# A change to a kernel

A Trainium2 kernel in Tile. Each change is traced through the code before it is run; then its result is given, and at the end why.

## The inputs

From the reference program:

~~~python
D_MODEL = 1024
BATCH = 1
SEQ = 1024
DEPTH = 1
HGRN_WIDTH = D_MODEL
HGRN_HEADS = 8
HGRN_EXPAND = HGRN_WIDTH // HGRN_HEADS
HGRN_HEAD_V = HGRN_WIDTH // HGRN_HEADS
HGRN_FDIM = HGRN_HEADS * HGRN_EXPAND
GLA_HEADS = 4
GLA_KEY = D_MODEL // 2
GLA_VAL = D_MODEL
GLA_HEAD_K = GLA_KEY // GLA_HEADS
GLA_HEAD_V = GLA_VAL // GLA_HEADS
GLA_GATE_RANK = 16
GLA_GATE_TAU = 16.0
N_BRANCH = 2
CHUNK = 64
EPS = 1e-6
F_FLOOR = 1e-20
IN_SPLITS = (HGRN_FDIM, HGRN_FDIM, HGRN_WIDTH, HGRN_WIDTH,
             GLA_KEY, GLA_KEY, GLA_VAL, GLA_VAL,
             GLA_GATE_RANK,
             N_BRANCH * D_MODEL)
D_IN = sum(IN_SPLITS)
IN_OFFSETS = tuple(int(v) for v in np.cumsum(IN_SPLITS)[:-1])
kernel_name = "hybrid_hgrn2_gla_adaln"
_drawn_inputs = setup_inputs
def setup_inputs(seed: int = 0) -> dict:
    key = jax.random.key(seed)
    ks = jax.random.split(key, 16)
    f32 = jnp.float32
    nrm = lambda k, shape, s: jax.random.normal(k, shape, f32) * s
    return {
        "x": nrm(ks[0], (BATCH, SEQ, D_MODEL), 1.0),
        "c": nrm(ks[1], (BATCH, D_MODEL), 1.0),
        "ada_w": nrm(ks[2], (DEPTH, D_MODEL, 3 * D_MODEL), 0.5 * D_MODEL ** -0.5),
        "ada_b": nrm(ks[3], (DEPTH, 3 * D_MODEL), 0.01),
        "norm_w": 1.0 + nrm(ks[4], (DEPTH, D_MODEL), 0.02),
        "w_in": nrm(ks[5], (DEPTH, D_MODEL, D_IN), D_MODEL ** -0.5),
        "hgrn_lb_logits": nrm(ks[6], (DEPTH, HGRN_FDIM), 0.5),
        "hgrn_norm_w": 1.0 + nrm(ks[7], (DEPTH, HGRN_WIDTH), 0.02),
        "gla_alpha_w": nrm(ks[8], (DEPTH, GLA_GATE_RANK, GLA_KEY), GLA_GATE_RANK ** -0.5),
        "gla_alpha_b": nrm(ks[9], (DEPTH, GLA_KEY), 0.1),
        "gla_norm_w": 1.0 + nrm(ks[10], (DEPTH, GLA_HEAD_V), 0.02),
        "w_branch": nrm(ks[11], (DEPTH, N_BRANCH, HGRN_WIDTH, D_MODEL), HGRN_WIDTH ** -0.5),
        "w_out": nrm(ks[12], (DEPTH, D_MODEL, D_MODEL), D_MODEL ** -0.5),
        "final_norm_w": 1.0 + nrm(ks[13], (D_MODEL,), 0.02),
    }
def setup_inputs(seed=0):
    import zlib
    import numpy as np
    out = dict(_drawn_inputs(seed))
    spreads = {}
    factors = {'ada_b': 8.0,
     'norm_w': 8.0,
     'hgrn_norm_w': 8.0,
     'gla_alpha_b': 8.0,
     'gla_norm_w': 8.0,
     'final_norm_w': 2.741}
    for name, (base, spread) in spreads.items():
        noise = np.random.default_rng([zlib.crc32(name.encode()), seed]).standard_normal(out[name].shape)
        drawn = base * np.exp(spread * noise) if base else spread * noise
        out[name] = __import__('jax').numpy.asarray(drawn.astype(out[name].dtype))
    for name, factor in factors.items():
        out[name] = (out[name] * factor).astype(out[name].dtype)
    return out
~~~

## The kernel

This version passes the check below. Parts that the changes do not touch are left out, as marked.

~~~python
from collections import deque
from contextlib import ExitStack
import concourse.bass as bass
import concourse.tile as tile
from concourse import mybir
from concourse.masks import make_identity
from concourse._compat import with_exitstack
# ... lines 8 to 13 stand in the diff
D = 1024
T = 1024
KT = D // P
NCH = T // P
EPS = 1e-6
F_FLOOR = 1e-20
TAU = 16.0
# ... lines 21 to 26 stand in the diff
        self.free_list = deque(range(n))
        self.owner = {}
        self.serial = 0
        self.low = n
    def get(self, shape, dtype=F32):
        if not self.free_list:
            self.dump()
        i = self.free_list.popleft()
        self.low = min(self.low, len(self.free_list))
        self.serial += 1
        t = self.pool.tile([P] + list(shape), dtype, tag=f"s{i}", name=f"b{self.serial}")
        import sys; self.owner[id(t)] = (i, t, f'{sys._getframe(1).f_code.co_name}:{sys._getframe(1).f_lineno}')
        return t
    def dump(self):
        import traceback, collections
        print(collections.Counter(w for _,_,w in self.owner.values()))
    def free(self, *tiles):
        for t in tiles:
            i, _, _ = self.owner.pop(id(t))
            self.free_list.append(i)
@with_exitstack
def hybrid_trunk_kernel(
    ctx: ExitStack,
    tc: tile.TileContext,
    x, c, ada_w, ada_b, norm_w, w_in, lb_logits, hgrn_norm_w,
    alpha_w, alpha_b, gla_norm_w, w_branch, w_out, final_norm_w,
    out,
):
    nc = tc.nc
    x2, o2 = x[0], out[0]
    w_in2 = w_in[0]
    cp = ctx.enter_context(tc.tile_pool(name="const", bufs=1))
    sp = ctx.enter_context(tc.tile_pool(name="slots", bufs=1))
    dp = ctx.enter_context(tc.tile_pool(name="dram", bufs=1, space=bass.MemoryType.DRAM))
    ps_d = ctx.enter_context(tc.tile_pool(name="ps_d", bufs=2, space=bass.MemoryType.PSUM))
    ps_s = ctx.enter_context(tc.tile_pool(name="ps_s", bufs=1, space=bass.MemoryType.PSUM))
    ps_m = ctx.enter_context(tc.tile_pool(name="ps_m", bufs=2, space=bass.MemoryType.PSUM))
    S = Slots(sp, N_SLOTS)
    cnt = [0]
    def dtile():
        cnt[0] += 1
        return ps_d.tile([P, T], F32, tag="d", name=f"pd{cnt[0]}")
    def mtile():
        cnt[0] += 1
        return ps_m.tile([P, 512], F32, tag="m", name=f"pm{cnt[0]}")
    sc_ps = ps_s.tile([P, T], F32, name="sc_ps")
    ident = cp.tile([P, P], F32, name="ident")
    make_identity(nc, ident)
    ones = cp.tile([P, P], F32, name="ones")
    nc.gpsimd.memset(ones, 1.0)
# ... lines 77 to 106 stand in the diff
    ssx = cp.tile([P, NCH], F32, name="ssx")
    rsx = cp.tile([P, NCH], F32, name="rsx")
    modv = cp.tile([P, 2, KT], F32, name="modv")
    amul = cp.tile([P, KT], F32, name="amul")
    def split(src, hi=None, lo=None):
        if hi is None:
            hi = S.get(list(src.shape[1:]), F32R)
            lo = S.get(list(src.shape[1:]), F32R)
        nc.scalar.copy(hi, src)
        nc.vector.tensor_sub(lo, src, hi.bitcast(F32))
        return hi, lo
# ... lines 118 to 142 stand in the diff
        nc.scalar.activation(b, b, AF.Identity, bias=modv[:, 0, d:d + 1], scale=amul[:, d:d + 1])
        split(b, h_hi[d][:, sl], h_lo[d][:, sl])
    def load_mod(d0, nd):
        kq = 4 // nd
        parts = []
        for kk in range(KT // kq):
            b = S.get([kq, 2, nd * P])
            for half in range(2):
                c0 = half * D + d0 * P
                nc.sync.dma_start(b[:, :, half, :], ada_w[0, kk * kq * P:(kk + 1) * kq * P, c0:c0 + nd * P].rearrange(
                    "(k p) f -> p k f", p=P))
            parts.append(b)
# ... lines 155 to 161 stand in the diff
                nc.vector.tensor_scalar_mul(acc, src, cs[:, k:k + 1])
            else:
                nc.vector.scalar_tensor_tensor(acc, src, cs[:, k:k + 1], acc, ALU.mult, ALU.add)
        pm = mtile()
        for half in range(2):
            for i in range(nd):
                o = pm[:, half * nd + i:half * nd + i + 1]
                for k in range(on_pe):
# ... lines 170 to 176 stand in the diff
                                       vec[:, R_NW + d0:R_NW + d0 + nd], ALU.add, ALU.mult)
    NG = 6
    wa_hi = [S.get([2, 512], F32R) for _ in range(4)]
    wa_lo = [S.get([2, 512], F32R) for _ in range(4)]
    wb_hi = [S.get([4, 256], F32R) for _ in range(2)]
    wb_lo = [S.get([4, 256], F32R) for _ in range(2)]
    def wg(part, k, f):
        wa, wb = ((wa_hi, wb_hi), (wa_lo, wb_lo))[part]
        if f < 4:
# ... lines 186 to 198 stand in the diff
    def qk_out(f, half, ps):
        dst = qk_t[f][:, half * 512:half * 512 + 512]
        if f < 4:
            nc.scalar.activation(dst, ps, AF.Copy, scale=P ** -0.5)
        else:
            nc.vector.tensor_copy(dst, ps)
    def make_ga(half):
        pg = mtile()
        nc.vector.memset(pg, 0.0)
        for r in range(2):
            for j in range(4):
                d = r * 4 + j
                nc.tensor.matmul(pg[32 * j:32 * j + 16, :], wga[:, d, :], hT[half, d // 2][:, d % 2, :],
                                 start=(r == 0), stop=(r == 1))
        nc.scalar.copy(ga4[:, half * 512:half * 512 + 512], pg)
# ... lines 214 to 241 stand in the diff
                                     start=(d == 0 and n == 0), stop=(d == KT - 1 and n == 2))
    ga4, aw4 = S.get([T]), S.get([512])
    nc.gpsimd.memset(aw4, 0.0)
    for j in range(4):
        nc.gpsimd.dma_start(aw4[32 * j:32 * j + 16, :], alpha_w[0])
    make_ga(0)
# ... lines 248 to 257 stand in the diff
            if f % 2 == 0:
                pd = dtile()
            ps = pd[:, (f % 2) * 512:(f % 2) * 512 + 512]
            for d in range(KT):
# ... lines 262 to 268 stand in the diff
    oml = cp.tile([P, 8], F32, name="oml")
# ... lines 270 to 275 stand in the diff
        nc.scalar.activation(lb, lb, AF.Exp)
        nc.vector.tensor_copy(lsm, lb)
        nc.vector.reciprocal(lsm, lsm)
        nc.vector.tensor_mul(lb, lb, lsm)
        nc.vector.tensor_sub(lb, lb, lb)
        nc.vector.tensor_scalar(lb, lb, 0.0, 1.0, ALU.max, ALU.min)
        nc.vector.tensor_scalar(oml, lb, -1.0, 1.0, ALU.mult, ALU.add)
    eye32 = cp.tile([P, 32], F32, name="eye32")
    nc.gpsimd.tensor_add(eye32, ident[:, 0:32], ident[:, 32:64])
    nc.gpsimd.tensor_add(eye32, eye32, ident[:, 64:96])
    nc.gpsimd.tensor_add(eye32, eye32, ident[:, 96:128])
# ... lines 287 to 293 left out
    for n in (1, 4):
        m = cp.tile([P, 8 // n, 6, n], F32, name=f"mask{n}")
# ... lines 296 to 300 left out
        masks[n] = m.bitcast(I32)
    m = cp.tile([P, 1, 16], F32, name="mask16")
    nc.gpsimd.memset(m, 1.0)
    band(m[0:32], 16, 32, 1, 0)
# ... lines 305 to 314 stand in the diff
        raw = S.get([KT, P])
        nc.sync.dma_start(raw[:, :, 0:w], src.rearrange("(k p) f -> p k f", p=P))
        return raw, w
    def split_feat(lw):
        raw, w = lw
        hi = S.get([KT, P], F32R)
        lo = S.get([KT, P], F32R)
        split(raw[:, :, 0:w], hi[:, :, 0:w], lo[:, :, 0:w])
        S.free(raw)
        return hi, lo
    def mm_feat(wt, rhs, ps, w=P):
        hi, lo = wt
        r_hi, r_lo = rhs
        for k in range(KT):
            n = 0
            for a, b in ((hi, r_hi), (hi, r_lo), (lo, r_hi)):
                for th in range(2):
                    nc.tensor.matmul(ps[0:w, th * 512:(th + 1) * 512], a[:, k, 0:w],
                                     b[k][:, th * 512:(th + 1) * 512],
                                     start=(k == 0 and n == 0), stop=(k == KT - 1 and n == 2))
                n += 1
            yield
    class Feat:
        raws, parts = 1, 2
        def __init__(self, src, rhs, done, w=P):
            self.src, self.rhs, self.done, self.w = src, rhs, done, w
        def load(self):
            self.lw = load_feat(self.src, self.w)
        def prep(self):
            self.wt = split_feat(self.lw)
        def run(self):
            ps = dtile()
            yield from mm_feat(self.wt, self.rhs(), ps, self.w)
            S.free(*self.wt)
            self.done(ps)
    class Vblk:
        raws, parts = 2, 4
        def __init__(self, col, done):
            self.col, self.done = col, done
        def load(self):
            self.raw = []
            for kk in range(2):
                b = S.get([4, 256])
                nc.sync.dma_start(b, w_in2[kk * 512:(kk + 1) * 512, self.col:self.col + 256].rearrange(
                    "(k p) f -> p k f", p=P))
                self.raw.append(b)
        def prep(self):
            self.wt = []
            for b in self.raw:
                hi = S.get([4, 256], F32R)
                lo = S.get([4, 256], F32R)
                split(b, hi, lo)
                self.wt.append((hi, lo))
                S.free(b)
        def run(self):
            v = [S.get([4, 256]) for _ in range(2)]
            for g in range(2):
                ps = dtile()
                for i in range(4):
                    t = g * 4 + i
                    for k in range(KT):
                        hi, lo = self.wt[k // 4]
                        lh, ll = h_hi[k][:, t * P:(t + 1) * P], h_lo[k][:, t * P:(t + 1) * P]
                        o = ps[:, i * 256:(i + 1) * 256]
                        nc.tensor.matmul(o, lh, hi[:, k % 4, :], start=(k == 0), stop=False)
                        nc.tensor.matmul(o, lh, lo[:, k % 4, :], start=False, stop=False)
                        nc.tensor.matmul(o, ll, hi[:, k % 4, :], start=False, stop=(k == KT - 1))
                        if k % 4 == 3:
                            yield
                nc.scalar.copy(v[g].rearrange("p a b -> p (a b)"), ps)
            for hi, lo in self.wt:
                S.free(hi, lo)
            self.done(v)
    rhs_h = lambda: (h_hi, h_lo)
    def attention(q, k, f, v, vo, V, post):
        nvh = V // P
# ... lines 391 to 449 left out
        for c0 in range(0, 1):
            for g in range(2):
                pg = px[:, g:16:2]
# ... lines 453 to 463 left out
        for n in (16, 32, 64):
# ... lines 465 to 486 left out
            nxt = tot[:, off:off + nb]
# ... lines 488 to 490 left out
            if n == 16:
                cpr(blk[:, :, 16:32], bc(masks[16], [NCH, 16]),
                    sc_ps[:, 512:640].rearrange("p (c t) -> p c t", c=NCH))
                for j in range(4):
                    nc.scalar.copy(scT[32 * j:32 * j + 32, :, 32 * j:32 * j + 32], blk[32 * j:32 * j + 32])
            elif n == 32:
                for hf in range(2):
                    nc.scalar.copy(scT[64 * hf:64 * hf + 32, :, 64 * hf + 32:64 * hf + 64],
                                   sc_ps[64 * hf:64 * hf + 32, 0:256].rearrange("p (c t) -> p c t", c=NCH))
            else:
                nc.scalar.copy(scT[0:64, :, 64:128], sc_ps[0:64, 512:1024].rearrange("p (c t) -> p c t", c=NCH))
            yield 2.5 if n == 16 else 2
        kT = S.get([NCH, P])
        for g in range(2):
            nt = 4 if g == 0 else 3
            pt = mtile()
            for i in range(nt):
                ch = g * 4 + i
                nc.tensor.transpose(pt[:, i * P:(i + 1) * P], k[:, ch * P:(ch + 1) * P], ident)
            nc.scalar.copy(kT[:, g * 4:g * 4 + nt, :].rearrange("p c s -> p (c s)"), pt[:, 0:nt * P])
        S.free(k)
        yield 1.5
        per = 512 // V
        spp = 1024 // V
        st = [S.get([1024]) for _ in range((7 + spp - 1) // spp)]
        def state(ch):
            return st[(ch - 1) // spp][:, ((ch - 1) % spp) * V:((ch - 1) % spp + 1) * V]
# ... lines 518 to 520 left out
        while ch < NCH - 1:
            g = min(per, NCH - 1 - ch)
            pu = mtile()
            for i in range(g):
                nc.tensor.matmul(pu[:, i * V:(i + 1) * V], kT[:, ch + i, :], vch(ch + i), start=True, stop=True)
            for i in range(g):
                u = pu[:, i * V:(i + 1) * V]
                if ch + i == 0:
                    nc.vector.tensor_copy(state(1), u)
                else:
                    nc.vector.scalar_tensor_tensor(state(ch + i + 1), state(ch + i), cur[:, ch + i:ch + i + 1], u,
                                                   ALU.mult, ALU.add)
# ... lines 533 to 540 stand in the diff
                    o = po[:, i * P:(i + 1) * P]
                    nc.tensor.matmul(o, vch(ch)[:, vh * P:(vh + 1) * P], scT[:, ch, :], start=True, stop=(ch == 0))
                    if ch:
                        nc.tensor.matmul(o, state(ch)[:, vh * P:(vh + 1) * P], q[:, ch * P:(ch + 1) * P],
                                         start=False, stop=True)
                post(vh, half, po)
                yield 1.5
        S.free(q, *st)
    class Stream:
        def __init__(self):
            self.jobs = []
            self.loaded = self.prepped = 0
            self.side = deque()
        def ahead(self, i, loads, preps):
# ... lines 555 to 567 stand in the diff
        def go(self, loads=2, preps=1):
            for i, job in enumerate(self.jobs):
                self.ahead(i, loads, 0)
                for u, _ in enumerate(job.run()):
                    if u == 3:
                        self.ahead(i, loads, preps)
                    self.weave(1)
            self.jobs_done()
        def weave(self, units):
# ... lines 577 to 580 left out
            while entry[1] <= 0:
                try:
                    entry[1] += next(entry[0])
# ... lines 584 to 586 left out
        def jobs_done(self):
            while self.side:
                for _ in self.side.popleft()[0]:
                    pass
    stream = Stream()
    J = stream.jobs
    y_g = [None] * 8
# ... lines 594 to 599 stand in the diff
                pz = mtile()
                nc.tensor.matmul(pz, aw4[:, h * P:(h + 1) * P], ga4[:, th * 512:(th + 1) * 512],
                                 start=True, stop=True)
                nc.scalar.activation(zb[:, th * 512:(th + 1) * 512], pz, AF.Identity,
                                     bias=vec[:, R_AB + h:R_AB + h + 1])
            nc.vector.tensor_scalar_min(m, zb, 0.0)
            nc.vector.scalar_tensor_tensor(zb, m, 2.0, zb, ALU.mult, ALU.subtract)
            nc.scalar.activation(zb, zb, AF.Exp)
            nc.scalar.activation(zb, zb, AF.Ln, bias=one_t)
            nc.vector.tensor_sub(m, m, zb)
# ... lines 610 to 617 stand in the diff
        def f(ps):
            s = S.get([T])
            nc.scalar.activation(s, ps, AF.Sigmoid)
# ... lines 621 to 623 left out
    def gla_attention(h):
        qk = g_state
        v = qk.pop(("v", h))
        g = {}
# ... lines 628 to 644 stand in the diff
            sl = slice(half * 512, half * 512 + 512)
            pn = mtile()
            nc.tensor.matmul(pn, ones, sq[0][:, sl], start=True, stop=True)
            nc.scalar.activation(rst[:, sl], pn, AF.Sqrt, bias=eps_t, scale=1.0 / 256)
        for half in range(4):
            sl = slice(half * 256, half * 256 + 256)
            nc.vector.reciprocal(rst[:, sl], rst[:, sl])
            for vh in range(2):
                nc.vector.tensor_mul(g[vh][:, sl], g[vh][:, sl], rst[:, sl])
            yield 1.5
        for vh in range(2):
            y_g[2 * h + vh] = g[vh]
        S.free(*sq.values())
    def gla_k_done(h):
        def f(ps):
            t = S.get([T])
# ... lines 661 to 665 left out
    def start_side(gen, wait=1):
        stream.side.append([gen, wait])
    class First:
        raws, parts = 0, 0
        def load(self):
            pass
        def prep(self):
            pass
        def run(self):
            pz = first_group()
            for i, _ in enumerate(pz):
                if i == 2:
                    make_ga(1)
                    start_side(alpha_side())
                yield
    J.append(First())
    for h in range(4):
        if h >= 2:
            J.append(Feat(col(C_GK + h * P), rhs_h, gla_k_done(h)))
        J.append(Feat(col(C_GZ + h * 256), rhs_h, silu_done(g_state, ("z", h, 0))))
        J.append(Feat(col(C_GZ + h * 256 + P), rhs_h, silu_done(g_state, ("z", h, 1))))
# ... lines 687 to 689 left out
        J.append(Vblk(C_GV + h * 256, v_done))
    gate1 = {}
    t1 = [None] * 8
    def mg_done(store, d):
        def f(ps):
            s = S.get([T])
# ... lines 696 to 698 left out
    def split_y(src, hi, lo):
        for i in range(8):
            if hi[i] is None and src[i] is not None:
                hi[i], lo[i] = split(src[i])
                S.free(src[i])
                src[i] = None
    def rhs_yg():
        while stream.side:
            for _ in stream.side.popleft()[0]:
                pass
# ... lines 709 to 711 left out
    t1_dram = dp.tile([KT - KEEP, P, T], F32, name="t1_dram")
    def ug_done(d):
        def f(ps):
            s = gate1.pop(d)
            nc.vector.tensor_mul(s, s, ps)
            if d >= KEEP:
                nc.gpsimd.dma_start(t1_dram[d - KEEP], s)
                S.free(s)
            else:
                t1[d] = s
# ... lines 722 to 734 stand in the diff
    ssq = [None]
    def hq_done(h):
        return silu_done(h_state, ("q", h))
    def hf_done(h):
        def fn(ps):
            f, k = S.get([T]), S.get([T])
            nc.scalar.activation(f, ps, AF.Sigmoid)
            nc.scalar.activation(k, ps, AF.Sigmoid, scale=-1.0)
            nc.vector.tensor_scalar(f, f, oml[:, h:h + 1], lb[:, h:h + 1], ALU.mult, ALU.add)
# ... lines 744 to 748 left out
    def hgrn_attention(h):
        st = h_state
        v = st[("v", h // 2)]
        y = [None]
# ... lines 753 to 767 stand in the diff
        else:
            nc.gpsimd.tensor_add(ssq[0], ssq[0], sq[0])
            S.free(sq[0])
    for h in range(8):
# ... lines 772 to 777 stand in the diff
        def z_done(ps, h=h):
            silu_done(h_state, ("z", h))(ps)
            start_side(hgrn_attention(h))
        J.append(Feat(col(C_HZ + h * P), rhs_h, z_done))
    gate0 = {}
    m_hi, m_lo = [None] * 8, [None] * 8
    mg32 = [None] * 8
    rst_h = [None]
    def rhs_yh():
        while stream.side:
            for _ in stream.side.popleft()[0]:
                pass
        split_y(y_h, yh_hi, yh_lo)
        if rst_h[0] is None:
            rst_h[0] = S.get([T])
            for half in range(2):
                sl = slice(half * 512, half * 512 + 512)
                pn = mtile()
                nc.tensor.matmul(pn, ones, ssq[0][:, sl], start=True, stop=True)
                nc.scalar.activation(rst_h[0][:, sl], pn, AF.Sqrt, bias=eps_t, scale=1.0 / D)
            for i in range(4):
                sl = slice(i * 256, i * 256 + 256)
                nc.vector.reciprocal(rst_h[0][:, sl], rst_h[0][:, sl])
            S.free(ssq[0])
        return yh_hi, yh_lo
    mg0_left = [8]
    def mg0_done(d):
        def f(ps):
            mg_done(gate0, d)(ps)
            mg0_left[0] -= 1
            if mg0_left[0] == 0:
                S.free(*h_hi, *h_lo)
        return f
    def uh_done(d):
        def f(ps):
            s = gate0.pop(d)
            if d + 1 >= KEEP and d + 1 < KT:
                t1[d + 1] = S.get([T])
# ... lines 816 to 819 left out
            S.free(t1[d])
            mg32[d] = s
            if mg0_left[0] == 0:
                split_y(mg32, m_hi, m_lo)
# ... lines 824 to 895 stand in the diff
def kernel(**inputs):
    import numpy as _np
    import concourse.bacc as _bacc
# ... lines 899 to 903 left out
    for name in _INS:
        a = _np.ascontiguousarray(inputs[name])
        arrays[f"in_{name}_dram"] = a
        args.append(nc.dram_tensor(f"in_{name}_dram", a.shape, _mybir.dt.from_np(a.dtype), kind="ExternalInput").ap())
    for i, (shape, dtype) in enumerate(_OUTS):
        dt = _mybir.dt.from_np(_np.dtype(dtype))
        args.append(nc.dram_tensor(f"out_{i}_dram", shape, dt, kind="ExternalOutput").ap())
# ... lines 911 to 915 left out
~~~

## The check

Each version is built for the chip and then run in the instruction-level simulator with its race detector on. The run must end, and the outputs must be finite and agree with the reference within bounds. A version can fail by a data race, a semaphore race, a deadlock, NaN or inf, wrong values, a read of memory that it has not written, or a refusal by the build. The simulator fills memory that was never written with NaN and refuses most reads of bytes that still belong to an earlier tile. Tile gives a tile its slot at its first write; tiles of one tag take their slots in the order in which the code first writes them, while other ready work may be reordered; a deadlock over slots is found when the kernel is built.

## Change 1, to the kernel above

~~~diff
--- before.py
+++ after.py
@@ -8,6 +8,7 @@
 F32 = mybir.dt.float32
 F32R = mybir.dt.float32r
 I32 = mybir.dt.int32
+BF16 = mybir.dt.bfloat16
 AF = mybir.ActivationFunctionType
 ALU = mybir.AluOpType
 P = 128
@@ -21,6 +22,7 @@
 C_HQ, C_HF, C_HI, C_HZ = 0, 1024, 2048, 3072
 C_GQ, C_GK, C_GV, C_GZ, C_GA, C_MG = 4096, 4608, 5120, 6144, 7168, 7184
 N_SLOTS = 46
+WARM = 30
 class Slots:
     def __init__(self, pool, n):
         self.pool = pool
@@ -77,30 +79,47 @@
     eps_t = cp.tile([P, 1], F32, name="eps_t")
     nc.gpsimd.memset(eps_t, EPS)
     one_t = ones[:, 0:1]
-    rows = cp.tile([64, P], F32, name="rows")
-    R_SH, R_SC, R_NW, R_LB, R_HN, R_AB, R_GN, R_C = 0, 8, 16, 24, 32, 40, 44, 46
-    nrow = 54
-    def row_load(r0, src, n):
-        nc.gpsimd.dma_start(rows[r0:r0 + n, :], src.rearrange("(r p) -> r p", p=P))
-    row_load(R_C, c[0], 8)
-    row_load(R_SH, ada_b[0, 0:2 * D], 16)
-    row_load(R_NW, norm_w[0], 8)
-    row_load(R_LB, lb_logits[0], 8)
-    row_load(R_HN, hgrn_norm_w[0], 8)
-    row_load(R_AB, alpha_b[0], 4)
-    row_load(R_GN, gla_norm_w[0], 2)
+    R_C, R_SH, R_SC, R_NW = 0, 8, 16, 24
+    R_LB, R_HN, R_AB, R_GN = 32, 40, 48, 52
+    rows_c = cp.tile([8, P], F32, name="rows_c")
+    rows_a = cp.tile([24, P], F32, name="rows_a")
+    rows_b = cp.tile([22, P], F32, name="rows_b")
+    vec = cp.tile([P, 54], F32, name="vec")
+    def row_load(eng, dst, src):
+        eng.dma_start(dst, src.rearrange("(r p) -> r p", p=P))
     def load_x(t):
         b = S.get([D])
         nc.sync.dma_start(b, x2[t * P:(t + 1) * P, :])
         return b
+    row_load(nc.sync, rows_c, c[0])
     x_t = [load_x(t) for t in range(4)]
-    pv = mtile()
-    nc.tensor.transpose(pv[:, 0:nrow], rows[0:nrow, :], ident[0:nrow, 0:nrow])
-    vec = cp.tile([P, nrow], F32, name="vec")
-    nc.vector.tensor_copy(vec, pv[:, 0:nrow])
+    row_load(nc.scalar, rows_a[0:16, :], ada_b[0, 0:2 * D])
+    row_load(nc.scalar, rows_a[16:24, :], norm_w[0])
+    row_load(nc.gpsimd, rows_b[0:8, :], lb_logits[0])
+    row_load(nc.gpsimd, rows_b[8:16, :], hgrn_norm_w[0])
+    row_load(nc.gpsimd, rows_b[16:20, :], alpha_b[0])
+    row_load(nc.gpsimd, rows_b[20:22, :], gla_norm_w[0])
+    def vec_rows(rows, n, at):
+        pv = mtile()
+        i = nc.tensor.transpose(pv[:, 0:n], rows, ident[0:n, 0:n])
+        nc.vector.tensor_copy(vec[:, at:at + n], pv[:, 0:n])
+        return i
+    order = ExitStack()
+    order.enter_context(tc.manual_schedule(engines={
+        mybir.EngineType.PE, mybir.EngineType.Activation, mybir.EngineType.DVE}))
+    wm = cp.tile([P, 512], BF16, name="wm")
+    nc.vector.memset(wm, 0.0)
+    vec_rows(rows_c, 8, R_C)
     cs = cp.tile([P, KT], F32, name="cs")
     nc.scalar.activation(cs, vec[:, R_C:R_C + 8], AF.Sigmoid)
+    warm = cp.tile([P, 1], F32, name="warm")
+    nc.scalar.activation(warm, cs[:, 0:1], AF.Sqrt)
     nc.vector.tensor_mul(cs, cs, vec[:, R_C:R_C + 8])
+    scT = cp.tile([P, NCH, P], F32, name="scT")
+    blk = cp.tile([P, NCH, 32], F32, name="blk")
+    xb = cp.tile([P, 32, 80], F32, name="xb")
+    scT_f = scT.rearrange("p c t -> p (c t)")
+    xb_f = xb.rearrange("p b c -> p (b c)")
     h_hi = [S.get([T], F32R) for _ in range(KT)]
     h_lo = [S.get([T], F32R) for _ in range(KT)]
     hT = {}
@@ -118,25 +137,29 @@
     def norm_x(half, xs):
         for i, xt in enumerate(xs):
             t = half * 4 + i
+            acc, r = ssx[:, t:t + 1], rsx[:, t:t + 1]
             junk = S.get([D])
-            nc.scalar.activation(junk, xt, AF.Square, accum_out=ssx[:, t:t + 1])
+            if i % 2:
+                nc.vector.scalar_tensor_tensor(junk, xt, 1.0, xt, ALU.mult, ALU.mult, accum_out=acc)
+            else:
+                nc.scalar.activation(junk, xt, AF.Square, accum_out=acc)
             S.free(junk)
-            nc.scalar.activation(rsx[:, t:t + 1], ssx[:, t:t + 1], AF.Sqrt, bias=eps_t, scale=1.0 / D)
-            nc.vector.reciprocal(rsx[:, t:t + 1], rsx[:, t:t + 1])
-            nc.vector.tensor_scalar_mul(xt, xt, rsx[:, t:t + 1])
-    def transpose_x(half, xs):
-        for d in range(KT):
-            if d % 2 == 0:
-                hT[half, d // 2] = S.get([2, 512])
-            pt = mtile() if half == 0 or d % 2 == 0 else mtile()
-            for i in range(4):
-                nc.tensor.transpose(pt[:, i * P:(i + 1) * P], xs[i][:, d * P:(d + 1) * P], ident)
-            dst = hT[half, d // 2][:, d % 2, :]
-            if d % 2:
-                nc.vector.tensor_copy(dst, pt)
-            else:
-                nc.scalar.copy(dst, pt)
-        S.free(*xs)
+            nc.scalar.activation(r, acc, AF.Sqrt, bias=eps_t, scale=1.0 / D)
+            nc.vector.reciprocal(r, r)
+            nc.vector.tensor_scalar_mul(xt, xt, r)
+    def transpose_x(half, xs, d):
+        if d % 2 == 0:
+            hT[half, d // 2] = S.get([2, 512])
+        pt = mtile()
+        for i in range(4):
+            nc.tensor.transpose(pt[:, i * P:(i + 1) * P], xs[i][:, d * P:(d + 1) * P], ident)
+        dst = hT[half, d // 2][:, d % 2, :]
+        if d % 2:
+            nc.vector.tensor_copy(dst, pt)
+        else:
+            nc.scalar.copy(dst, pt)
+        if d == KT - 1:
+            S.free(*xs)
     def make_h(half, d):
         b = hT[half, d // 2][:, d % 2, :]
         sl = slice(half * 512, half * 512 + 512)
@@ -155,7 +178,7 @@
         return parts
     def make_mod(d0, nd, parts, on_pe):
         kq = 4 // nd
-        acc = S.get([2, nd * P])
+        acc = scT_f[:, (d0 // 2 % 2) * 512:(d0 // 2 % 2) * 512 + 2 * nd * P].rearrange("p (a f) -> p a f", a=2)
         for k in range(on_pe, KT):
             src = parts[k // kq][:, k % kq]
             if k == on_pe:
@@ -170,7 +193,7 @@
                     nc.tensor.matmul(o, parts[k // kq][:, k % kq, half, i * P:(i + 1) * P], cs[:, k:k + 1],
                                      start=(k == 0), stop=False)
                 nc.tensor.matmul(o, acc[:, half, i * P:(i + 1) * P], one_t, start=(on_pe == 0), stop=True)
-        S.free(acc, *parts)
+        S.free(*parts)
         nc.vector.tensor_add(modv[:, :, d0:d0 + nd], pm[:, 0:2 * nd].rearrange("p (a b) -> p a b", a=2),
                              vec[:, R_SH:R_SH + 16].rearrange("p (a b) -> p a b", a=2)[:, :, d0:d0 + nd])
         nc.vector.scalar_tensor_tensor(amul[:, d0:d0 + nd], modv[:, 1, d0:d0 + nd], 1.0,
@@ -186,13 +209,12 @@
             return wa[k // 2][:, k % 2, f * P:(f + 1) * P]
         return wb[k // 4][:, k % 4, (f - 4) * P:(f - 3) * P]
     def load_wg(k):
-        raw = S.get([NG * P])
+        raw = xb_f[:, (k % 3) * 768:(k % 3) * 768 + 768]
         nc.sync.dma_start(raw, w_in[0, k * P:(k + 1) * P, C_GQ:C_GQ + NG * P])
         return raw
     def prep_wg(k, raw):
         split(raw[:, 0:512], wa_hi[k // 2][:, k % 2, :], wa_lo[k // 2][:, k % 2, :])
         split(raw[:, 512:768], wb_hi[k // 4][:, k % 4, :], wb_lo[k // 4][:, k % 4, :])
-        S.free(raw)
     g_state = {}
     wga = cp.tile([P, KT, 16], F32, name="wga")
     nc.gpsimd.dma_start(wga, w_in[0, :, C_GA:C_GA + 16].rearrange("(k p) f -> p k f", p=P))
@@ -214,28 +236,40 @@
         S.free(*[hT[half, i] for i in range(4)])
     blocks = [(0, 1), (1, 1), (2, 2), (4, 2), (6, 2)]
     mods, raws = {}, {}
-    def loads(bi):
-        d0, nd = blocks[bi]
-        mods[bi] = load_mod(d0, nd)
-        for k in range(d0, d0 + nd):
-            raws[k] = load_wg(k)
-    loads(0)
+    def load_mods(bi):
+        mods[bi] = load_mod(*blocks[bi])
+    def load_w(k):
+        raws[k] = load_wg(k)
+    for bi in range(3):
+        load_mods(bi)
+        load_w(bi)
     norm_x(0, x_t)
-    transpose_x(0, x_t)
+    vec_rows(rows_a, 24, R_SH)
+    order.close()
+    make_mod(0, 1, mods.pop(0), 4)
+    transpose_x(0, x_t, 0)
+    transpose_x(0, x_t, 1)
+    for i in range(WARM):
+        nc.tensor.matmul(sc_ps[:, 0:512], wm[:, 0:P], wm, start=True, stop=True)
     acc0 = [dtile(), dtile()]
     accs = [acc0[f // 2][:, (f % 2) * 512:(f % 2) * 512 + 512] for f in range(4)]
     accs += [sc_ps[:, 0:512], sc_ps[:, 512:1024]]
     for bi, (d0, nd) in enumerate(blocks):
-        if bi + 1 < len(blocks):
-            loads(bi + 1)
-        else:
-            x_t = [load_x(t) for t in range(4, 8)]
-        make_mod(d0, nd, mods.pop(bi), 4 if bi == 0 else 1)
+        if bi:
+            make_mod(d0, nd, mods.pop(bi), 0)
         for d in range(d0, d0 + nd):
             make_h(0, d)
             prep_wg(d, raws.pop(d))
+            if d + 3 < KT:
+                load_w(d + 3)
+            if d in (0, 2):
+                load_mods(3 + d // 2)
+            if d == 4:
+                x_t2 = [load_x(t) for t in range(4, 8)]
+            if d + 2 < KT:
+                transpose_x(0, x_t, d + 2)
             if d == KT - 1:
-                norm_x(1, x_t)
+                norm_x(1, x_t2)
             for f in range(NG):
                 for n, (a, b) in enumerate(((0, h_hi), (1, h_hi), (0, h_lo))):
                     nc.tensor.matmul(accs[f], wg(a, d, f), b[d][:, 0:512],
@@ -248,10 +282,9 @@
     qk_t = [S.get([T]) for _ in range(NG)]
     for f in range(NG):
         g_state[("q", f) if f < 4 else ("k", f - 4)] = qk_t[f]
-    transpose_x(1, x_t)
-    for f in range(NG):
         qk_out(f, 0, accs[f])
     for d in range(KT):
+        transpose_x(1, x_t2, d)
         make_h(1, d)
     def first_group():
         for f in range(NG):
@@ -262,7 +295,8 @@
                 for n, (a, b) in enumerate(((0, h_hi), (1, h_hi), (0, h_lo))):
                     nc.tensor.matmul(ps, wg(a, d, f), b[d][:, 512:1024],
                                      start=(d == 0 and n == 0), stop=(d == KT - 1 and n == 2))
-                yield
+                if d % 2:
+                    yield
             qk_out(f, 1, ps)
         S.free(*wa_hi, *wa_lo, *wb_hi, *wb_lo)
     lb = cp.tile([P, 8], F32, name="lb")
@@ -270,6 +304,7 @@
     lmx = cp.tile([P, 8], F32, name="lmx")
     lsm = cp.tile([P, 8], F32, name="lsm")
     def lower_bound():
+        tc.keep_in_program_order(vec_rows(rows_b, 22, R_LB))
         logit = vec[:, R_LB:R_LB + 8]
         nc.vector.tensor_copy(lmx, logit)
         nc.vector.tensor_sub(lb, logit, lmx)
@@ -305,10 +340,7 @@
     for qd in range(1, 4):
         nc.gpsimd.tensor_copy(m[32 * qd:32 * qd + 32], m[0:32])
     masks[16] = m.bitcast(I32)
-    scT = cp.tile([P, NCH, P], F32, name="scT")
     nc.gpsimd.memset(scT, 0.0)
-    blk = cp.tile([P, NCH, 32], F32, name="blk")
-    xb = cp.tile([P, 32, 80], F32, name="xb")
     tots = [cp.tile([P, 376], F32, name=f"tot{i}") for i in range(2)]
     head_no = [0]
     def load_feat(src, w=P):
@@ -533,8 +565,8 @@
             ch += g
             yield 1.5
         S.free(kT)
-        for half in range(2):
-            for vh in range(nvh):
+        for vh in range(nvh):
+            for half in range(2):
                 po = mtile()
                 for i in range(4):
                     ch = half * 4 + i
@@ -555,13 +587,13 @@
             room = lambda: len(S.free_list)
             while self.loaded < min(len(self.jobs), i + 1 + loads):
                 job = self.jobs[self.loaded]
-                if self.loaded > i and room() < job.raws + 1:
+                if self.loaded > i and room() < job.raws + 4:
                     break
                 job.load()
                 self.loaded += 1
             while self.prepped < min(self.loaded, i + 1 + preps):
                 job = self.jobs[self.prepped]
-                if self.prepped > i and room() < job.parts:
+                if self.prepped > i and room() < job.parts + 1:
                     break
                 job.prep()
                 self.prepped += 1
@@ -594,6 +626,7 @@
     yg_hi, yg_lo = [None] * 8, [None] * 8
     alphas = {}
     def alpha_side():
+        lower_bound()
         for h in range(4):
             zb, m = S.get([T]), S.get([T])
             for th in range(2):
@@ -610,8 +643,6 @@
             nc.scalar.activation(m, m, AF.Exp, scale=1.0 / TAU)
             S.free(zb)
             alphas[h] = m
-            if h == 0:
-                lower_bound()
             yield 4
         S.free(ga4, aw4)
     def silu_done(store, key):
@@ -628,17 +659,15 @@
         sq = {}
         def post(vh, half, po):
             if half == 0:
-                g[vh] = S.get([T])
+                g[vh] = qk.pop(("z", h, vh))
                 sq[vh] = S.get([T])
             sl = slice(half * 512, half * 512 + 512)
             nc.scalar.activation(sq[vh][:, sl], po, AF.Square)
             nc.vector.scalar_tensor_tensor(g[vh][:, sl], po, vec[:, R_GN + vh:R_GN + vh + 1],
-                                           qk[("z", h, vh)][:, sl], ALU.mult, ALU.mult)
+                                           g[vh][:, sl], ALU.mult, ALU.mult)
         yield from attention(qk.pop(("q", h)), qk.pop(("k", h)), alphas[h], v, 0, 256, post)
         S.free(*v)
         nc.gpsimd.tensor_add(sq[0], sq[0], sq[1])
-        for vh in range(2):
-            S.free(qk.pop(("z", h, vh)))
         yield 2.5
         rst = sq[1]
         for half in range(2):
@@ -722,13 +751,34 @@
             if d == 7:
                 S.free(*yg_hi, *yg_lo)
         return f
-    LOOK = 3
+    LOOK = 4
     for d in range(LOOK):
         J.append(Feat(col(C_MG + D + d * P), rhs_h, mg_done(gate1, d)))
     for d in range(8):
         J.append(Feat(w_branch[0, 1, :, d * P:(d + 1) * P], rhs_yg, ug_done(d)))
         if d + LOOK < 8:
             J.append(Feat(col(C_MG + D + (d + LOOK) * P), rhs_h, mg_done(gate1, d + LOOK)))
+    gate_b = [None]
+    def gate_side():
+        gacc, gbias = S.get([D]), S.get([D])
+        nc.sync.dma_start(gbias[0:1, :], ada_b[0:1, 2 * D:3 * D])
+        for k in range(KT):
+            b = S.get([D])
+            nc.sync.dma_start(b, ada_w[0, k * P:(k + 1) * P, 2 * D:3 * D])
+            if k == 0:
+                nc.vector.tensor_scalar_mul(gacc, b, cs[:, 0:1])
+            else:
+                nc.vector.scalar_tensor_tensor(gacc, b, cs[:, k:k + 1], gacc, ALU.mult, ALU.add)
+            S.free(b)
+            yield 1
+        gate_b[0] = S.get([D])
+        for half in range(2):
+            sl = slice(half * 512, half * 512 + 512)
+            pg = mtile()
+            nc.tensor.matmul(pg, ones, gacc[:, sl], start=True, stop=False)
+            nc.tensor.matmul(pg, ones[0:1, :], gbias[0:1, sl], start=False, stop=True)
+            nc.scalar.copy(gate_b[0][:, sl], pg)
+        S.free(gacc, gbias)
     h_state = {}
     y_h = [None] * 8
     yh_hi, yh_lo = [None] * 8, [None] * 8
@@ -753,15 +803,14 @@
         sq = [None]
         def post(vh, half, po):
             if half == 0:
-                y[0], sq[0] = S.get([T]), S.get([T])
+                y[0], sq[0] = st.pop(("z", h)), S.get([T])
             sl = slice(half * 512, half * 512 + 512)
             nc.scalar.activation(sq[0][:, sl], po, AF.Square)
             nc.vector.scalar_tensor_tensor(y[0][:, sl], po, vec[:, R_HN + h:R_HN + h + 1],
-                                           st[("z", h)][:, sl], ALU.mult, ALU.mult)
+                                           y[0][:, sl], ALU.mult, ALU.mult)
         yield from attention(st.pop(("q", h)), st.pop(("k", h)), st.pop(("f", h)), v, (h % 2) * P, P, post)
         if h % 2:
             S.free(*v)
-        S.free(st.pop(("z", h)))
         y_h[h] = y[0]
         if ssq[0] is None:
             ssq[0] = sq[0]
@@ -772,6 +821,8 @@
         if h % 2 == 0:
             def v_done2(v, h=h):
                 h_state[("v", h // 2)] = v
+                if h == 0:
+                    start_side(gate_side())
             J.append(Vblk(C_HI + h * P, v_done2))
         J.append(Feat(col(C_HQ + h * P), rhs_h, hq_done(h)))
         J.append(Feat(col(C_HF + h * P), rhs_h, hf_done(h)))
@@ -824,72 +875,72 @@
             if d == 7:
                 S.free(*yh_hi, *yh_lo, rst_h[0])
         return f
-    LOOK2 = 2
+    LOOK2 = 3
     for d in range(LOOK2):
         J.append(Feat(col(C_MG + d * P), rhs_h, mg0_done(d)))
     for d in range(8):
         J.append(Feat(w_branch[0, 0, :, d * P:(d + 1) * P], rhs_yh, uh_done(d)))
         if d + LOOK2 < 8:
             J.append(Feat(col(C_MG + (d + LOOK2) * P), rhs_h, mg0_done(d + LOOK2)))
-    stream.go()
-    gacc = S.get([D])
-    for k in range(KT):
-        b = S.get([D])
-        nc.sync.dma_start(b, ada_w[0, k * P:(k + 1) * P, 2 * D:3 * D])
-        if k == 0:
-            nc.vector.tensor_scalar_mul(gacc, b, cs[:, 0:1])
-        else:
-            nc.vector.scalar_tensor_tensor(gacc, b, cs[:, k:k + 1], gacc, ALU.mult, ALU.add)
-        S.free(b)
-    gbias = S.get([D])
-    nc.sync.dma_start(gbias[0:1, :], ada_b[0:1, 2 * D:3 * D])
-    fnw = S.get([D])
-    nc.sync.dma_start(fnw, final_norm_w.partition_broadcast(P))
-    gate_b = S.get([D])
-    for half in range(2):
-        sl = slice(half * 512, half * 512 + 512)
-        pg = mtile()
-        nc.tensor.matmul(pg, ones, gacc[:, sl], start=True, stop=False)
-        nc.tensor.matmul(pg, ones[0:1, :], gbias[0:1, sl], start=False, stop=True)
-        nc.scalar.copy(gate_b[:, sl], pg)
-    S.free(gacc, gbias)
-    xr = []
-    for t in range(NCH):
-        b = S.get([D])
-        nc.sync.dma_start(b, x2[t * P:(t + 1) * P, :])
-        xr.append(b)
     sso = cp.tile([P, NCH, 2], F32, name="sso")
     rso = cp.tile([P, NCH], F32, name="rso")
-    for half in range(2):
-        sl = slice(half * 512, half * 512 + 512)
-        wt = []
-        for kk in range(4):
-            raw = S.get([2, 512])
-            nc.sync.dma_start(raw, w_out[0, kk * 256:(kk + 1) * 256, sl].rearrange("(k p) f -> p k f", p=P))
-            hi, lo = split(raw)
-            S.free(raw)
-            wt.append((hi, lo))
-        for t in range(NCH):
-            po = dtile()[:, 0:512]
-            for k in range(KT):
-                hi, lo = wt[k // 2]
-                lh, ll = m_hi[k][:, t * P:(t + 1) * P], m_lo[k][:, t * P:(t + 1) * P]
-                nc.tensor.matmul(po, lh, hi[:, k % 2, :], start=(k == 0), stop=False)
-                nc.tensor.matmul(po, lh, lo[:, k % 2, :], start=False, stop=False)
-                nc.tensor.matmul(po, ll, hi[:, k % 2, :], start=False, stop=(k == KT - 1))
-            tmp = S.get([512])
-            nc.vector.tensor_mul(tmp, po, gate_b[:, sl])
-            nc.vector.tensor_add(xr[t][:, sl], xr[t][:, sl], tmp)
-            nc.scalar.activation(tmp, xr[t][:, sl], AF.Square, accum_out=sso[:, t, half:half + 1])
-            S.free(tmp)
-            if half == 1:
-                nc.vector.tensor_add(rso[:, t:t + 1], sso[:, t, 0:1], sso[:, t, 1:2])
-                nc.scalar.activation(rso[:, t:t + 1], rso[:, t:t + 1], AF.Sqrt, bias=eps_t, scale=1.0 / D)
-                nc.vector.reciprocal(rso[:, t:t + 1], rso[:, t:t + 1])
-                nc.vector.scalar_tensor_tensor(xr[t], xr[t], rso[:, t:t + 1], fnw, ALU.mult, ALU.mult)
-                nc.sync.dma_start(o2[t * P:(t + 1) * P, :], xr[t])
-        for hi, lo in wt:
-            S.free(hi, lo)
+    xr = [None] * NCH
+    fnw = [None]
+    class OutBlk:
+        raws, parts = 4, 8
+        def __init__(self, half):
+            self.half, self.sl = half, slice(half * 512, half * 512 + 512)
+        def load(self):
+            self.raw = []
+            for kk in range(4):
+                b = S.get([2, 512])
+                nc.sync.dma_start(b, w_out[0, kk * 256:(kk + 1) * 256, self.sl].rearrange("(k p) f -> p k f", p=P))
+                self.raw.append(b)
+        def prep(self):
+            self.wt = []
+            for b in self.raw:
+                self.wt.append(split(b))
+                S.free(b)
+        def run(self):
+            half, sl = self.half, self.sl
+            if half == 0:
+                fnw[0] = S.get([D])
+                nc.sync.dma_start(fnw[0], final_norm_w.partition_broadcast(P))
+                xr[0] = load_x(0)
+            for t in range(NCH):
+                if half == 0 and t + 1 < NCH:
+                    xr[t + 1] = load_x(t + 1)
+                po = dtile()[:, 0:512]
+                for k in range(KT):
+                    hi, lo = self.wt[k // 2]
+                    lh, ll = m_hi[k][:, t * P:(t + 1) * P], m_lo[k][:, t * P:(t + 1) * P]
+                    nc.tensor.matmul(po, lh, hi[:, k % 2, :], start=(k == 0), stop=False)
+                    nc.tensor.matmul(po, lh, lo[:, k % 2, :], start=False, stop=False)
+                    nc.tensor.matmul(po, ll, hi[:, k % 2, :], start=False, stop=(k == KT - 1))
+                r = xr[t][:, sl]
+                tmp = blk.rearrange("p c t -> p (c t)") if False else xb_f[:, (t % 2) * 512:(t % 2) * 512 + 512]
+                nc.vector.tensor_mul(tmp, po, gate_b[0][:, sl])
+                nc.vector.tensor_add(r, r, tmp)
+                junk = xb_f[:, 1024 + (t % 2) * 512:1024 + (t % 2) * 512 + 512]
+                nc.scalar.activation(junk, r, AF.Square, accum_out=sso[:, t, half:half + 1])
+                f = fnw[0]
+                if half == 0:
+                    nc.vector.tensor_mul(r, r, f[:, sl])
+                else:
+                    rs = rso[:, t:t + 1]
+                    nc.vector.tensor_add(rs, sso[:, t, 0:1], sso[:, t, 1:2])
+                    nc.scalar.activation(rs, rs, AF.Sqrt, bias=eps_t, scale=1.0 / D)
+                    nc.vector.reciprocal(rs, rs)
+                    nc.scalar.activation(xr[t][:, 0:512], xr[t][:, 0:512], AF.Copy, scale=rs)
+                    nc.sync.dma_start(o2[t * P:(t + 1) * P, 0:512], xr[t][:, 0:512])
+                    nc.vector.scalar_tensor_tensor(r, r, rs, f[:, sl], ALU.mult, ALU.mult)
+                    nc.sync.dma_start(o2[t * P:(t + 1) * P, 512:1024], r)
+                yield
+            for hi, lo in self.wt:
+                S.free(hi, lo)
+    J.append(OutBlk(0))
+    J.append(OutBlk(1))
+    stream.go()
 _INS = ['x', 'c', 'ada_w', 'ada_b', 'norm_w', 'w_in', 'hgrn_lb_logits', 'hgrn_norm_w',
         'gla_alpha_w', 'gla_alpha_b', 'gla_norm_w', 'w_branch', 'w_out', 'final_norm_w']
 _OUTS = [((1, 1024, 1024), 'float32')]
~~~

### Trace

1. Hunks in order.
- `BF16`, `WARM = 30` added.
- `rows` split into `rows_c` [8], `rows_a` [24], `rows_b` [22]; new `vec` columns: C 0, SH 8, SC 16, NW 24, LB 32, HN 40, AB 48, GN 52; `vec_rows` fills them in three calls; `manual_schedule` on PE, ACT, DVE; `wm`, `warm`; `scT`, `blk`, `xb` allocated early.
- `norm_x`: odd tiles square on DVE with `accum_out`; `transpose_x` takes one `d`.
- `make_mod`: `acc` becomes a view of `scT_f`.
- `load_wg`: `raw` becomes one of three windows of `xb_f`.
- First loop rewritten: three blocks preloaded, warm matmuls into `sc_ps`, `on_pe` 0.
- Second-half transposes interleaved with `make_h(1, d)`.
- `first_group` yields on odd `d`.
- `lower_bound` fills `vec[:, 32:54]`, runs first in `alpha_side`.
- `attention` loops swapped; `ahead` margins raised.
- `post` writes in place into the z tile (GLA, HGRN).
- `LOOK` 4, `LOOK2` 3; `gate_side`; `OutBlk` jobs.

2. Is each `vec` column written before its read? 0:8 by `vec_rows(rows_c, 8, R_C)` before the Sigmoid. 8:32 by `vec_rows(rows_a, 24, R_SH)` before `make_mod(0, 1, ...)`; rows 0:16 are ada_b, 16:24 norm_w, so R_NW = 8 + 16 = 24. In `rows_b`, 32 + 8 = 40, 32 + 16 = 48, 32 + 20 = 52, end 54. `lower_bound()` precedes the read of `R_AB`. The GLA `post` reads `R_GN` from a side queued behind `alpha_side`. Every reader finds its columns filled.

3. `warm` takes Sqrt of a sigmoid value, traced before `tensor_mul(cs, cs, ...)` makes `cs` negative; Tile orders that write after the read. Finite.

4. The `xb_f` windows: 32 × 80 = 2560 floats, windows 0:768, 768:1536, 1536:2304. `load_w(0..2)` fill them. At d = 0, `prep_wg(0)` reads window 0, then `load_w(3)` rewrites it. At d = 4, `load_w(7)` rewrites window 1 after `prep_wg(4)`. No load overtakes its window's reader in trace order, and the tile's history carries the wait.

5. `acc` windows: d0 = 0, 1, 2, 4, 6 give offsets 0, 0, 512, 0, 512, widths 256, 256, 512, 512, 512, inside 1024. With `on_pe = 0`, `k == on_pe` overwrites `acc` and the single matmul has `start=True, stop=True`. `nc.gpsimd.memset(scT, 0.0)` is traced after all of these, so attention still starts from zeros.

6. Does the first loop outrun its 46 slots, so that `popleft()` raises? `x_t` 4, `h_hi`/`h_lo` 16, `wa`/`wb` 12: 32. `load_mod`: nd = 1 gives kq = 4, 2 parts; nd = 2 gives kq = 2, 4 parts. Blocks 0..2 add 8: 40; `junk` peaks 41. `make_mod(0)` 38; `hT[0,0]` 39. d = 0: `load_mods(3)` 43, `hT[0,1]` 44. Block 1 frees 2: 42. Block 2 frees 4: 38; d = 2: `load_mods(4)` 42, `hT[0,2]` 43. Block 3: 39; d = 4: `x_t2` 43, `hT[0,3]` 44; d = 5 transposes column 7 and frees `x_t`: 40. Block 4: 36. Then `ga4`, `aw4` 38, `make_ga(0)` frees four: 34, `qk_t` 40, `hT[1,0..3]` 44, `x_t2` freed: 40. Peak 44.

7. Can a reused slot wait on itself? A new tile waits for the readers of the slot's previous tile, all traced before the `S.free`. `h_hi`, `wa_*` and `wb_*` are written late but hold their tags from `get` onward, and any earlier tile on those tags was freed before. Inside the manual region the DVE order is memset, copy, mul, norm steps, copy; each depends only on earlier-traced work and DMAs. No cycle forms from these lines.

8. Warm matmuls: bf16 operands, fp32 output of 512 columns, one bank, `start=True`. `accs[4]` later opens the same bank with `start=(d == 0 and n == 0)`; the Trainium skill, PSUM — Partial Sum Buffer, states that matmuls complete in program order and that the first one clears the bits and overwrites. `pm` keeps bufs = 2 and each `mtile()` is drained right after it is filled.

9. `make_ga(1)` at `i == 2`: does it read `hT[1, *]` after all `make_h(1, d)`? The d-loop ends before `First.run`. The changed yield count (24 instead of 48) moves weaving and the places of `u == 3` and `i == 2`; both are still reached.

10. In-place `post`. GLA: `g[vh] = qk.pop(("z", h, vh))` at half 0; both z jobs precede the `Vblk`. With swapped loops the order is (0,0), (0,1), (1,0), (1,1); half 0 always comes first. Output and second input are the same slice, element for element, one PSUM input. The removed frees match: the tile now lives on as `y_g`/`y_h`, freed in `split_y`. HGRN `z_done` stores z before `start_side`. Ownership balances.

11. Is `gate_b[0]` set before `OutBlk`? It is assigned after the last `yield 1`; `rhs_yh` exhausts every side generator with `for _ in ...: pass`, so the tail runs. `gbias[0:1]` alone is written and alone read.

12. Slots around `OutBlk`. During the gate phase: h 16, `yh_hi`/`yh_lo` 16, `rst_h`, `gate_b`, up to four kept `t1` or reloads, three `gate0`, weights. Unsplit `mg32` accumulates while freed `t1` shrink. This is near 46, and `KEEP` and lines 709 to 711, 816 to 819 are left out, so the total cannot be formed. The guards `room() < job.raws + 4` and `room() < job.parts + 1` hold back prefetch. After d = 7: m 16, `gate_b` 1, weights 8, `fnw` 1, `xr` up to 8: 34; prefetch of half 1 needs 8 free for raws, 9 for prep. At job 1: 26 + 4 raws, `split` peaks +2 per raw with one freed: 35. That fits.

13. Output arithmetic. Half 0: `sso` is accumulated from `r` before `tensor_mul(r, r, f[:, sl])`, then half 1 scales columns 0:512 by `rs` and 512:1024 by `rs` and `f`. Both halves get residual × rs × fnw. `tmp` uses 0:1024, `junk` 1024:2048 of `xb_f`, each written before read, after attention's last use. The new `load_x` prefetch for t = 7 is issued at t = 6. The DVE `accum_out` in `norm_x` sums x·1·x per instruction; its signature in the builder is left out.

14. Weighing. No step led to a failure. The open places are the slot count of step 12 and the builder calls `manual_schedule`, `keep_in_program_order` and DVE `accum_out`, whose bodies are not printed. The riskiest new access is the reuse of `scT` as `acc` and `xb` as staging; it is closed by `nc.gpsimd.memset(scT, 0.0)` traced afterwards and by `load_w(d + 3)` following `prep_wg(d, ...)`. How attention first writes `xb` is left out, but no initial fill of it was removed. The version should pass; a refusal at build over slots is the next most likely result.

Verdict before the run: it passes the check (chance of passing: 62 in 100).

### Result

The version passed the check.

## Why change 1 passed

A near version read memory that it had not written, or went out of bounds:

~~~text
RuntimeError: Attempt to read data for sbuf tensor modv_138 (id: 41) accessed memory that's uninitialized
~~~

From that version to this one (the hunks that bear on the fault; 6 others are left out):

~~~diff
--- before.py
+++ after.py
@@ -157,11 +154,15 @@
         for i in range(4):
             nc.tensor.transpose(pt[:, i * P:(i + 1) * P], xs[i][:, d * P:(d + 1) * P], ident)
+        dst = hT[half, d // 2][:, d % 2, :]
+        if d % 2:
+            nc.vector.tensor_copy(dst, pt)
+        else:
+            nc.scalar.copy(dst, pt)
         if d == KT - 1:
             S.free(*xs)
-        return pt
-    def make_h(half, d, pt):
+    def make_h(half, d):
         b = hT[half, d // 2][:, d % 2, :]
         sl = slice(half * 512, half * 512 + 512)
-        nc.scalar.activation(b, pt, AF.Identity, bias=modv[:, 0, d:d + 1], scale=amul[:, d:d + 1])
+        nc.scalar.activation(b, b, AF.Identity, bias=modv[:, 0, d:d + 1], scale=amul[:, d:d + 1])
         split(b, h_hi[d][:, sl], h_lo[d][:, sl])
     def load_mod(d0, nd):
@@ -185,6 +186,4 @@
             else:
                 nc.vector.scalar_tensor_tensor(acc, src, cs[:, k:k + 1], acc, ALU.mult, ALU.add)
-            if k % 4 == 3:
-                yield
         pm = mtile()
         for half in range(2):
@@ -248,52 +244,35 @@
         load_mods(bi)
         load_w(bi)
-    for i in range(4):
-        norm_x(0, i, x_t[i])
-    keep_warm(WARM)
+    norm_x(0, x_t)
     vec_rows(rows_a, 24, R_SH)
-    drain(make_mod(0, 1, mods.pop(0), 4))
-    pts = {}
-    pts[0] = transpose_x(0, x_t, 0)
-    make_h(0, 0, pts.pop(0))
-    prep_wg(0, raws.pop(0))
-    load_w(3)
-    load_mods(3)
-    drain(make_mod(1, 1, mods.pop(1), 0))
-    pts[1] = transpose_x(0, x_t, 1)
+    order.close()
+    make_mod(0, 1, mods.pop(0), 4)
+    transpose_x(0, x_t, 0)
+    transpose_x(0, x_t, 1)
+    for i in range(WARM):
+        nc.tensor.matmul(sc_ps[:, 0:512], wm[:, 0:P], wm, start=True, stop=True)
     acc0 = [dtile(), dtile()]
     accs = [acc0[f // 2][:, (f % 2) * 512:(f % 2) * 512 + 512] for f in range(4)]
     accs += [sc_ps[:, 0:512], sc_ps[:, 512:1024]]
-    nxt = iter(range(2, len(blocks)))
-    cur_mod = None
-    for d in range(KT):
-        if d + 1 < KT:
-            make_h(0, d + 1, pts.pop(d + 1))
-            prep_wg(d + 1, raws.pop(d + 1))
-            if d + 4 < KT:
-                load_w(d + 4)
-            if d == 2:
-                load_mods(4)
+    for bi, (d0, nd) in enumerate(blocks):
+        if bi:
+            make_mod(d0, nd, mods.pop(bi), 0)
+        for d in range(d0, d0 + nd):
+            make_h(0, d)
+            prep_wg(d, raws.pop(d))
+            if d + 3 < KT:
+                load_w(d + 3)
+            if d in (0, 2):
+                load_mods(3 + d // 2)
             if d == 4:
                 x_t2 = [load_x(t) for t in range(4, 8)]
-        if d % 2 == 0 and d < 6:
-            bi = 2 + d // 2
-            cur_mod = make_mod(*blocks[bi], mods.pop(bi), 0)
-        if d >= 5 and d < 7:
-            for i in (0, 1):
-                norm_x(1, (d - 5) * 2 + i, x_t2[(d - 5) * 2 + i])
-        for f in range(NG):
-            for n, (a, b) in enumerate(((0, h_hi), (1, h_hi), (0, h_lo))):
-                nc.tensor.matmul(accs[f], wg(a, d, f), b[d][:, 0:512],
-                                 start=(d == 0 and n == 0), stop=(d == KT - 1 and n == 2))
-            if f == 2 and cur_mod is not None:
-                next(cur_mod, None)
-        if d % 2 == 0 and cur_mod is not None:
-            pass
-        if cur_mod is not None and d == 0:
-            drain(cur_mod)
-        elif cur_mod is not None and d % 2:
-            drain(cur_mod)
-        if d + 2 < KT:
-            pts[d + 2] = transpose_x(0, x_t, d + 2)
+            if d + 2 < KT:
+                transpose_x(0, x_t, d + 2)
+            if d == KT - 1:
+                norm_x(1, x_t2)
+            for f in range(NG):
+                for n, (a, b) in enumerate(((0, h_hi), (1, h_hi), (0, h_lo))):
+                    nc.tensor.matmul(accs[f], wg(a, d, f), b[d][:, 0:512],
+                                     start=(d == 0 and n == 0), stop=(d == KT - 1 and n == 2))
     ga4, aw4 = S.get([T]), S.get([512])
     nc.gpsimd.memset(aw4, 0.0)
~~~

The easiest place to break is the reworked first loop, where `modv` and `amul` are filled block by block and `make_h(0, d)` reads column `d` of both. `blocks` covers columns 0, 1, 2:4, 4:6 and 6:8. `make_mod(0, 1, mods.pop(0), 4)` stands before the loop, and `if bi: make_mod(d0, nd, mods.pop(bi), 0)` is traced whole before `for d in range(d0, d0 + nd)`, so each column's writer precedes its reader.

The rule comes from the code and the check: a read traced before the first write of those bytes in its tile has no writer to wait on and meets bytes that the tile has not written.

The near version made `make_mod` a generator with `if k % 4 == 3: yield`. Block (4, 2) starts at d = 2 and gets one `next(cur_mod, None)`, which stops after k = 3, short of the `tensor_add` into `modv`. At d = 3, `make_h(0, d + 1, pts.pop(d + 1))` reads `modv[:, 0, 4:5]` at the top of the trip; a second `next` stops after k = 7, and only `drain(cur_mod)` at the end of that trip writes columns 4:6. The message names `modv_138` as uninitialized but no column; column 4 is the first one read unwritten in trace order, and column 6 is read early in the same way at d = 5. Block (2, 2) escaped through the drain at `d == 0`. A run on the chip: not run.

The trace in hindsight. No step checked that `modv` and `amul` columns are written before `make_h` reads them, the place where the near version broke; steps 5 and 6 only passed over that loop. Steps 2 to 6 closed other risks of the opening section, and the slot count of step 6 recounts to a peak of 44.

Step 12 is unsupported in "up to four kept `t1`": `KEEP` is not printed, so no number follows. Step 12 also undercounts the end. On its own numbers the guards let the four raws of half 1 load during `OutBlk(0)` and be split at `u == 3`, with 35 slots held and 11 free. The count then reaches 42 once all eight `xr` are in, not 34 or 35, and it still fits 46.

Step 6 leaned on the free of four `hT` tiles seen only as diff context; steps 12 to 14 rested on left-out lines. The pass settles, for the build and simulator, the late slot total, `manual_schedule`, `keep_in_program_order` and the DVE `accum_out`.

To carry over. When a loop is re-pipelined around a small table filled in blocks, such as `modv`, list for each trip which columns have been written in trace order and which the trip reads. Where the writer is a generator, count its yields to see on which call the final write is traced.
